# A change to a kernel

A Trainium2 kernel in Tile. Each change is traced through the code before it is run; then its result is given, and at the end why.

## The inputs

From the reference program:

~~~python
D_MODEL = 1024
BATCH = 1
SEQ = 256
DEPTH = 2
GRID_W = 64
CTX_LEN = 256
Q_BLOCK = 128
ROPE_BASE = 10000.0
NORM_EPS = 1e-6
SUBLN_EPS = 1e-5
A_HEADS = 4
A_DIM = 64
A_WIDTH = A_HEADS * 2 * A_DIM
A_COLS = 3 * A_WIDTH
B_HEADS = 4
B_NOPE = 64
B_ROPE = 32
B_VDIM = 64
B_Q_RANK = 192
B_KV_RANK = 128
B_WIDTH = B_HEADS * B_VDIM
B_COLS = B_Q_RANK + B_KV_RANK + B_ROPE
C_HEADS = 4
C_DIM = 64
C_WIDTH = C_HEADS * C_DIM
C_DECAY_LORA = 64
C_ICLR_LORA = 64
C_GATE_LORA = 128
C_GN_EPS = 64e-5
C_COLS = 3 * C_WIDTH + 2 * C_DECAY_LORA + 2 * C_ICLR_LORA + C_GATE_LORA
D_MIX = A_WIDTH + B_WIDTH + C_WIDTH
N_IN = A_COLS + B_COLS + C_COLS
IN_SPLITS = [A_COLS, A_COLS + B_COLS]
C_SPLITS = [int(s) for s in np.cumsum([C_WIDTH, C_WIDTH, C_WIDTH, C_DECAY_LORA, C_DECAY_LORA, C_ICLR_LORA, C_ICLR_LORA])]
D_FF = 256 * ((8 * D_MODEL // 3 + 255) // 256)
kernel_name = "hybrid_dit_diffattn_mla_rwkv7_block"
F32 = jnp.float32
~~~

The reference program's inputs, by name, type and shape:

~~~text
x: float32 [1, 256, 1024]
c: float32 [1, 1024]
ctx: float32 [1, 256, 1024]
c_ctx: float32 [1024]
ada_w: float32 [2, 1024, 6144]
ada_b: float32 [2, 6144]
mix_pre_g: float32 [2, 1024]
mix_post_g: float32 [2, 1024]
ffn_pre_g: float32 [2, 1024]
ffn_post_g: float32 [2, 1024]
w_in: float32 [2, 1024, 3040]
w_out: float32 [2, 1024, 1024]
lam_q1: float32 [2, 64]
lam_k1: float32 [2, 64]
lam_q2: float32 [2, 64]
lam_k2: float32 [2, 64]
a_subln_g: float32 [2, 128]
b_q_norm_g: float32 [2, 192]
b_w_q_up: float32 [2, 192, 384]
b_kv_norm_g: float32 [2, 128]
b_w_kv_up: float32 [2, 128, 512]
c_mu_prev: float32 [2, 1152]
c_mu_next: float32 [2, 1152]
c_w0: float32 [2, 2, 256]
c_w2: float32 [2, 2, 64, 256]
c_a0: float32 [2, 2, 256]
c_a2: float32 [2, 2, 64, 256]
c_g2: float32 [2, 128, 256]
c_k_k: float32 [2, 256]
c_k_a: float32 [2, 256]
c_r_k: float32 [2, 4, 64]
c_gn_g: float32 [2, 256]
c_gn_b: float32 [2, 256]
ffn_w_up: float32 [2, 1024, 5632]
ffn_conv_w: float32 [2, 3, 5632]
ffn_conv_b: float32 [2, 5632]
ffn_w_down: float32 [2, 2816, 1024]
~~~

## The kernel

This version passes the check below. Parts that the changes do not touch are left out, as marked.

~~~python
import math
from contextlib import ExitStack
import numpy as np
import concourse.bass as bass
import concourse.tile as tile
from concourse import mybir
from concourse._compat import with_exitstack
F32 = mybir.dt.float32
F32R = mybir.dt.float32r
I32 = mybir.dt.int32
AF = mybir.ActivationFunctionType
ALU = mybir.AluOpType
AX = mybir.AxisListType
PSUM = bass.MemoryType.PSUM
DRAM = bass.MemoryType.DRAM
P = 128
DM = 1024
KT = DM // P
SQ = 256
NL = 2
DFF = 2816
NFF = DFF // P
N_IN = 3040
EPS = 1e-6
SUBLN_EPS = 1e-5
GN_EPS = 64e-5
DECAY = math.exp(-0.5)
CTX, LAT = 0, 1
_PP = {}
# ... lines 30 to 37 left out
NPP = _n
_CC = {}
# ... lines 40 to 46 left out
NCC = _n
def _constants():
    c = np.zeros((P, NCC), np.float32)
    def put(name, a):
        lo, hi = _CC[name]
        c[: a.shape[0], lo:hi] = a
    p = np.arange(P)
    put("ident", np.eye(P, dtype=np.float32))
    put("ones2", (p[:, None] // 64 == p[None, :] // 64).astype(np.float32))
    put("scan", np.tile((np.arange(256) % 64 != 0).astype(np.float32), (P, 1)))
    s = (p % 64)[:, None]
    i = np.arange(64)[None, :]
    mask = np.concatenate([s < i, s <= i, s < i, s <= 63 - i], axis=1)
    put("mask", mask.astype(np.float32))
    h = ((p % 32) // 16)[:, None]
    put("par", (h == np.arange(2)[None, :]).astype(np.float32))
    rows = (np.arange(SQ) // 64).astype(np.float32)
    cols = (np.arange(SQ) % 64).astype(np.float32)
    for d, cn, sn in ((64, "cosa", "sina"), (32, "cosb", "sinb")):
        nf = d // 4
        inv = (np.float32(10000.0) ** (-np.arange(nf, dtype=np.float32) / np.float32(nf))).astype(np.float32)
        f = p % d
        axis, half, j = f // (2 * nf), (f % (2 * nf)) // nf, f % nf
        pos = np.where(axis[:, None] == 0, rows[None, :], cols[None, :])
        ang = (pos * inv[j][:, None]).astype(np.float32)
        put(cn, np.cos(ang).astype(np.float32))
        put(sn, np.sin(ang).astype(np.float32) * np.where(half == 0, -1.0, 1.0).astype(np.float32)[:, None])
    put("sel", (p[:, None] % 32 == np.arange(2)[None, :]).astype(np.float32))
    put("hsel", (p[:, None] // 64 == np.arange(2)[None, :]).astype(np.float32))
    return c
@with_exitstack
def tile_trunk(ctx: ExitStack, tc, A, out):
    nc = tc.nc
    sb = ctx.enter_context(tc.tile_pool(name="sb", bufs=1))
    psp = ctx.enter_context(tc.tile_pool(name="psp", bufs=1, space=PSUM))
    drp = ctx.enter_context(tc.tile_pool(name="drp", bufs=1, space=DRAM))
    uid = [0]
    def nm(s):
        uid[0] += 1
        return f"{s}_{uid[0]}"
    BUFS = dict(h=8, hc=4, hl=4, otc=4, otl=4, wrs=8, wrm=3, whm=3, wlm=3, wro=4, who=4, wlo=4, wra=6, wrf=3, whf=4, wlf=4, at=3, c4=14, d4=14, rk=4, xsc=1, xsd=1, xn=2, nf=4, dg=2, ar=2, gv=2, pa=6, oh=2, sh=2, ob=1, stc=2, std=2, xt=4, gt=2, qk=4, va=2, bm=3, lx=1, wx=1, vb=1, bq=3, pc=4)
    def T(tag, shape, dt=F32, pool=None):
        return sb.tile(shape, dt, tag=tag, name=nm(tag), bufs=BUFS[tag])
    PB = dict(g=2, acc=4, r=2)
    def PS(tag):
        return psp.tile([P, 512], F32, tag=tag, name=nm(tag), bufs=PB[tag])
    V, S, G, TE = nc.vector, nc.scalar, nc.gpsimd, nc.tensor
    RING = 4096 - (NCC + 2 * NPP + 16 + 256 + 1024 + 192 + 48 + 24)
    ILV = False
    PRE = 2
    TAIL_O = 4
    TAIL_F = 3
    LAG = 2
    LCH = 6
    ORD = 2
    NPER = 4096
    pers = sb.tile([P, NPER], F32, tag="pers", name="pers", bufs=1)
    poff = [0]
    def keep(n):
        poff[0] += n
        assert poff[0] <= NPER
        return pers[:, poff[0] - n : poff[0]]
    cst = keep(NCC)
    NFIRST = _CC["sel"][1]
    nc.sync.dma_start(out=cst[:, 0:NFIRST], in_=A["cst"][:, 0:NFIRST])
    def C(name):
        lo, hi = _CC[name]
        return cst[:, lo:hi]
    def after(ins, first):
        if first is not None:
            tc.add_manual_dep(
                ins.ins, first.ins.name,
                mybir.DependencyInfo(mybir.DependencyClass.Sync, mybir.DependencyReason.DATA), reason="late load",
            )
    ident = C("ident")
    pps = []
    for l in range(NL):
        pps.append(keep(NPP))
    nc.sync.dma_start(out=pps[0], in_=A["pp"][0])
    def PPc(l, name, i=None, n=None):
        lo, hi = _PP[name]
        if i is None:
            return pps[l][:, lo:hi]
        return pps[l][:, lo + i : lo + i + (n or 1)]
    x_t = [None] * 4
    x_dram = [drp.tile([P, DM], F32, tag=f"xd{i}", name=f"xd{i}") for i in range(4)]
    def load_x(j, first=False, late=None):
        x_t[j] = T("xt", [P, DM])
        if first:
            src = (A["ctx"] if j < 2 else A["x"])[0, (j % 2) * P : (j % 2 + 1) * P, :]
        else:
            src = x_dram[j]
        after(nc.sync.dma_start(out=x_t[j], in_=src), late)
    ring = keep(RING)
    rpos = [0]
    def tiny(n, dt=F32):
        if rpos[0] + n > RING:
            rpos[0] = 0
        rpos[0] += n
        return ring[:, rpos[0] - n : rpos[0]]
    def rsqrt(v, n):
        y, xh, t = tiny(n), tiny(n), tiny(n)
        V.tensor_scalar(y.bitcast(I32), v.bitcast(I32), -0.5, float(0x5F3759DF), ALU.mult, ALU.add)
        V.tensor_scalar(xh, v, -0.5, None, ALU.mult)
        for _ in range(3):
            V.tensor_tensor(t, y, xh, ALU.mult)
            V.tensor_tensor(t, t, y, ALU.mult)
            V.scalar_tensor_tensor(y, t, 1.5, y, ALU.add, ALU.mult)
        return y
    phase = ["s", None, 0]
    def split(full, tag, shape):
        h = T(tag[0], shape, F32R)
        lo = T(tag[1], shape, F32R)
        return h, lo
    def wload(src, a):
        ph = phase[0]
        raw = T("wr" + ph, [P, 1024])
        n = a * src.shape[-1]
        dma = nc.sync.dma_start(out=raw[:, :n].rearrange("p (a b) -> p a b", a=a), in_=src)
        if phase[2] < BUFS["wr" + ph]:
            after(dma, phase[1])
            phase[2] += 1
        return raw, ph
    def wgroup(src, a, b, loaded=None):
        n = a * b
        raw, ph = loaded or wload(src, a)
        h = T("wh" + ph, [P, 1024], F32R)
        lo = T("wl" + ph, [P, 1024], F32R)
        S.activation(h[:, :n], raw[:, :n], AF.Copy)
        V.tensor_tensor(lo[:, :n], raw[:, :n], h.bitcast(F32)[:, :n], ALU.subtract)
        return (
            h[:, :n].rearrange("p (a b) -> p a b", a=a),
            lo[:, :n].rearrange("p (a b) -> p a b", a=a),
        )
    def mm3(ps, lh, rh, start, stop):
        first = TE.matmul(ps, lh[0], rh[0], start=start, stop=False)
        TE.matmul(ps, lh[0], rh[1], start=False, stop=False)
        TE.matmul(ps, lh[1], rh[0], start=False, stop=stop)
        return first
    cc = keep(16).rearrange("p (k c) -> p k c", c=2)
    nc.sync.dma_start(out=cc, in_=A["cc"])
    ca = keep(256).rearrange("p (k c) -> p k c", c=32)
    G.memset(ca, 0.0)
    S.activation(ca[:, :, 0:2], cc, AF.Silu)
    gate_dram = {}
    mods = []
    for l in range(NL):
        mods.append(keep(96).rearrange("p (a b) -> p a b", b=2))
        for g in (2, 5):
            gate_dram[l, g] = drp.tile([2, DM], F32, tag=f"gate{l}{g}", name=f"gate{l}{g}")
    agate = [None, 0]
    saved_phase = [None]
    AT = dict(s="r", m="acc", f="g")
    def ada_chunk(l, ch):
        saved = list(phase)
        saved_phase[0] = phase[0]
        if phase[0] == "m":
            phase[:] = ["a"] + agate
        elif phase[0] == "f":
            phase[:] = ["a", None, 0]
        started = ada_cols(l, ch)
        if saved[0] == "m":
            agate[:] = phase[1:]
        phase[:] = saved
        return started
    def ada_cols(l, ch):
        part = ch // 2
        at = AT[saved_phase[0]]
# ... lines 215 to 226 left out
        rows, pg = rp[:, 0:512], rp[:, 512:1024]
        S.activation(rows, ps, AF.Copy)
        if part in (2, 5):
            half = ch % 2
            name = "mix_post_g" if part == 2 else "ffn_post_g"
            cs = slice(half * 512, half * 512 + 512)
            gb = T("ar", [P, DM])
# ... lines 234 to 236 left out
            TE.matmul(p2[0:2, :], C("sel"), rows, start=True, stop=True)
            V.tensor_tensor(pg[0:2, :], p2[0:2, :], gb[0:2, 0:512], ALU.add)
            V.tensor_tensor(pg[0:2, :], pg[0:2, :], gb[0:2, 512:1024], ALU.mult)
            nc.sync.dma_start(out=gate_dram[l, part][:, cs], in_=pg[0:2, :])
        else:
            p2 = PS(at)
            for j in range(4):
                TE.matmul(p2[:, 2 * j : 2 * j + 2], rows[:, j * P : (j + 1) * P], C("sel"), start=True, stop=True)
            V.tensor_tensor(mods[l][:, ch * 4 : ch * 4 + 4, :], p2[:, 0:8].rearrange("p (a b) -> p a b", b=2),
                            PPc(l, "adab", ch * 4, 4).rearrange("p (a b) -> p a b", b=1).to_broadcast((P, 4, 2)), ALU.add)
        return started
    def modulation(l, base, gname, s):
        col = 1 - s
        sc = tiny(2 * KT)
        V.scalar_tensor_tensor(
            sc[:, 0:KT], mods[l][:, (base + 1) * KT : (base + 2) * KT, col], 1.0, PPc(l, gname), ALU.add, ALU.mult
        )
        V.tensor_copy(sc[:, KT:], mods[l][:, base * KT : (base + 1) * KT, col])
        return sc
    def gate_tile(l, g, s, late):
        t = T("gt", [P, DM])
        after(nc.sync.dma_start(out=t, in_=gate_dram[l, g][1 - s].partition_broadcast(P)), late)
        return t
    def norm_stat(xt, dg):
        junk = T("xn", [P, DM])
        ss = tiny(1)
        S.activation(junk, xt, AF.Square, accum_out=ss)
        v = tiny(1)
        V.tensor_scalar(v, ss, 1.0 / DM, EPS, ALU.mult, ALU.add)
        V.tensor_scalar(dg, ident, rsqrt(v, 1), None, ALU.mult)
    def joint_h():
        hs = []
        for _ in range(KT // 2):
            h, lo = T("h", [P, 2, 512], F32R), T("h", [P, 2, 512], F32R)
            hs.append((h, lo, h.bitcast(F32)))
        return hs, [(hs[k // 2][0][:, k % 2], hs[k // 2][1][:, k % 2]) for k in range(KT)]
    def stream_h(tag):
        ts = [T(tag, [P, 4, SQ], F32R) for _ in range(KT // 2)]
        hs = [(t[:, 0:2], t[:, 2:4], t.bitcast(F32)[:, 0:2]) for t in ts]
        return hs, [(ts[k // 2][:, k % 2], ts[k // 2][:, 2 + k % 2]) for k in range(KT)]
    def norm_mod(hs, xts, dgs, sc, c0, tags):
        cs = slice(c0, c0 + SQ)
        for kp in range(KT // 2):
            ps = PS(tags[kp % len(tags)])
            full = T("nf", [P, 2, 512])
            for i in range(2):
                k = 2 * kp + i
                for j in range(2):
                    TE.matmul(ps[:, i * SQ + j * P : i * SQ + (j + 1) * P], xts[j][:, k * P : (k + 1) * P], dgs[j],
                              start=True, stop=True)
                S.activation(full[:, i, 0:SQ], ps[:, i * SQ : (i + 1) * SQ], AF.Identity,
                             bias=sc[:, KT + k : KT + k + 1], scale=sc[:, k : k + 1])
            h, lo, hf = hs[kp]
            V.tensor_copy(h[:, :, cs], full[:, :, 0:SQ])
            V.tensor_tensor(lo[:, :, cs], full[:, :, 0:SQ], hf[:, :, cs], ALU.subtract)
    def hsl(hk, lo, hi):
        return hk[0][:, lo:hi], hk[1][:, lo:hi]
    class Both:
        def __init__(self, joint=None, streams=None):
            self.joint, self.streams = joint, streams
        def tok(self, k, j):
            if self.joint:
                return hsl(self.joint[k], j * P, (j + 1) * P)
            return hsl(self.streams[j // 2][k], j % 2 * P, (j % 2 + 1) * P)
        def project(self, ps, wg, lo):
            if self.joint:
                parts = [(lo, 512, self.joint, lo)]
            else:
                parts = [(s * SQ, (s + 1) * SQ, self.streams[s], 0) for s in (CTX, LAT) if s * SQ >= lo]
            for c0, c1, hk, h0 in parts:
                for k in range(KT):
                    ins = mm3(ps[:, c0:c1], (wg[0][:, k, :], wg[1][:, k, :]), hsl(hk[k], h0, h0 + c1 - c0), k == 0, k == KT - 1)
            return ins
    def tap3(ps, o, n, wp, wc, wn, bias):
        if bias is None:
            S.activation(o[:, : n * SQ], ps[:, : n * SQ], AF.Identity, scale=wc)
        else:
            S.activation(o[:, : n * SQ], ps[:, : n * SQ], AF.Identity, scale=wc, bias=bias)
        p3 = ps[:, : n * SQ].rearrange("p (s t) -> p s t", t=SQ)
        o3 = o[:, : n * SQ].rearrange("p (s t) -> p s t", t=SQ)
        V.scalar_tensor_tensor(o3[:, :, 1:SQ], p3[:, :, 0 : SQ - 1], wp, o3[:, :, 1:SQ], ALU.mult, ALU.add)
        V.scalar_tensor_tensor(o3[:, :, 0 : SQ - 1], p3[:, :, 1:SQ], wn, o3[:, :, 0 : SQ - 1], ALU.mult, ALU.add)
    prms = [keep(24) for _ in range(NL)]
    sumsq = {(0, CTX): keep(8), (0, LAT): keep(8), (1, LAT): keep(8)}
    sbd = []
    for i in range(2):
        t = keep(512).rearrange("p (d e n) -> p d e n", d=4, e=2)
        G.memset(t, 0.0)
        sbd.append(t)
    def c_weights(l, m):
        c0 = 1888 + m * P
        return A["w_in"][l][:, c0 : c0 + P].rearrange("(k p) c -> p k c", p=P)
    def rwkv(l, lx, w2a2):
        w2, a2, g2 = w2a2[:, 0:256], w2a2[:, 256:512], lx[:, 512:768]
        after(nc.sync.dma_start(out=w2, in_=A["c_w2"][l].rearrange("d r c -> (d r) c")), phase[1])
        after(nc.sync.dma_start(out=a2, in_=A["c_a2"][l].rearrange("d r c -> (d r) c")), phase[1])
        after(nc.sync.dma_start(out=g2, in_=A["c_g2"][l]), phase[1])
        prm = prms[l]
        V.scalar_tensor_tensor(prm[:, 0:9], PPc(l, "mup"), -1.0, PPc(l, "mun"), ALU.mult, ALU.subtract)
        V.tensor_scalar(prm[:, 0:9], prm[:, 0:9], 1.0, None, ALU.add)
        V.tensor_scalar(prm[:, 9:17], pps[l][:, _PP["w0"][0] : _PP["a0"][1]], 0.5, None, ALU.mult)
        V.tensor_scalar(prm[:, 17:19], PPc(l, "ka"), 0.5, None, ALU.mult)
        V.tensor_scalar(prm[:, 19:21], PPc(l, "ka"), -0.5, 1.0, ALU.mult, ALU.add)
        wlal, kT, rT, vT = (T("rk", [P, 2, 512]) for _ in range(4))
        glT = lx[:, 0:512]
        dst = {0: rT[:, 0], 1: rT[:, 1], 2: kT[:, 0], 3: kT[:, 1], 4: vT[:, 0], 5: vT[:, 1],
               6: wlal[:, 0], 7: wlal[:, 1], 8: glT}
        def project(hk, ms, lo, hi, tag, loaded={}):
            n = hi - lo
            for m in ms:
                wg = wgroup(c_weights(l, m), KT, P, loaded.get(m))
                ps = PS(tag)
                for k in range(KT):
                    ins = mm3(ps[:, :n], (wg[0][:, k, :], wg[1][:, k, :]), hk[k], k == 0, k == KT - 1)
                tap3(ps, dst[m][:, lo:hi], n // SQ, PPc(l, "mup", m), prm[:, m : m + 1], PPc(l, "mun", m), None)
                if m == 6:
                    S.activation(wlal[:, 0, lo:hi], wlal[:, 0, lo:hi], AF.Tanh)
            return ins
        state = [None]
        def seq(s, tag, oT):
            state[0] = rwkv_seq(l, s, oT is not None, prm, w2, a2, g2, rT, kT, vT, wlal, glT, state[0], oT, tag)
        return project, seq
    chain = [None, None]
    def rwkv_seq(l, s, want, prm, w2, a2, g2, rT, kT, vT, wlal, glT, state, oT, rt):
        t0 = s * SQ
        c4 = "c4" if s == CTX else "d4"
        ts = slice(t0, t0 + SQ)
        cum = T(c4, [P, 4, SQ])
        ta = T(c4, [P, 4, SQ])
        for dsti, src, wmat, pc in ((cum, wlal[:, 0], w2, 9), (ta, wlal[:, 1], a2, 13)):
            for d in range(2):
                ps = PS(rt)
                rhs = src[d * 64 : (d + 1) * 64, ts]
                if d:
# ... lines 371 to 374 left out
                for pr in range(2):
                    pd = pr * 2 + d
                    S.activation(dsti[:, pd, :], ps[:, pr * SQ : (pr + 1) * SQ], AF.Tanh, scale=0.5,
                                 bias=prm[:, pc + pd : pc + pd + 1])
        V.tensor_scalar(cum, cum, 0.5, 0.5, ALU.mult, ALU.add)
        for pd in range(4):
            V.tensor_tensor_scan(cum[:, pd, :], C("scan"), cum[:, pd, :], 0.0, ALU.mult, ALU.add)
        Pd = T(c4, [P, 4, SQ])
        iP = T(c4, [P, 4, SQ])
        S.activation(Pd, cum, AF.Exp, scale=-DECAY)
        S.activation(iP, cum, AF.Exp, scale=DECAY)
        PC = tiny(16)
# ... lines 387 to 389 left out
        for pr in range(2):
            S.activation(ksq[:, pr, :], kT[:, pr, ts], AF.Square, scale=PPc(l, "kk", pr))
        psn = PS(rt)
        for j in range(2):
            for pr in range(2):
# ... lines 395 to 400 left out
        V.tensor_copy(rne, rn.rearrange("p (j h o) -> p j h o", j=2, o=1).to_broadcast((P, 2, 4, 64)))
        psk = PS(rt)
        for pr in range(2):
            for j in range(2):
# ... lines 405 to 408 left out
        for pr in range(2):
            V.scalar_tensor_tensor(kk[:, pr, :], kT[:, pr, ts], PPc(l, "kk", pr), psk[:, pr * SQ : (pr + 1) * SQ],
                                   ALU.mult, ALU.mult)
        AR = [T(c4, [P, 2, 4, 2, 64]) for _ in range(2)]
        BK = [T(c4, [P, 2, 4, 2, 64]) for _ in range(2)]
        kd = cum
        for pr in range(2):
            S.activation(kd[:, 2 * pr : 2 * pr + 2, :], ta[:, 2 * pr : 2 * pr + 2, :], AF.Identity,
                         scale=prm[:, 17 + pr : 18 + pr], bias=prm[:, 19 + pr : 20 + pr])
        def rev(ap, d):
            return ap[:, ::-1] if d else ap
        def rev3(ap, d):
            return ap[:, :, ::-1] if d else ap
        for d in range(2):
            V.tensor_tensor(kd[:, d::2, :], kd[:, d::2, :], rev3(kT[:, :, ts], d), ALU.mult)
            V.scalar_tensor_tensor(ta[:, d::2, :], ta[:, d::2, :], 1.0, rev3(kk, d), ALU.add, ALU.mult)
        for pr in range(2):
            p2 = slice(2 * pr, 2 * pr + 2)
# ... lines 427 to 431 left out
            for d in range(2):
                pd = 2 * pr + d
                kv = rev(kk[:, pr, :], d).rearrange("p (c i) -> p c i", i=64)
                pv = Pd[:, pd, :].rearrange("p (c i) -> p c i", i=64)
                V.tensor_tensor(AR[pr][:, d, :, 0, 1:64], kv[:, :, 1:64], pv[:, :, 0:63], ALU.mult)
                V.tensor_copy(AR[pr][:, d, :, 0, 0:1], kv[:, :, 0:1])
                if want:
                    rr = rT[:, pr, ts].rearrange("p (c i) -> p c i", i=64)
                    pw = pv
                    if d:
                        rr = rr[:, ::-1, :]
                        pw = pw[:, :, ::-1]
                    V.tensor_tensor(AR[pr][:, d, :, 1, :], rr, pw, ALU.mult)
        if want:
            m = ksq
            V.tensor_tensor(m, kd[:, 0::2, :], kd[:, 1::2, :][:, :, ::-1], ALU.add)
            pb = PS(rt)
            for pr in range(2):
                V.scalar_tensor_tensor(m[:, pr, :], rT[:, pr, ts], PPc(l, "rk", pr), m[:, pr, :], ALU.mult, ALU.mult)
                TE.matmul(pb[:, pr * SQ : (pr + 1) * SQ], C("ones2"), m[:, pr, :], start=True, stop=True)
            V.tensor_tensor(bv, pb.rearrange("p (a b) -> p a b", a=2), vT[:, :, ts], ALU.mult)
        SC = []
# ... lines 454 to 456 left out
        mask4 = C("mask").rearrange("p (r d n) -> p r d n", r=1, d=2)
        ncol = 128 if want else 64
        for c in range(4):
            sc = T(c4, [P, 4, 2, P])
            pe, po = PS(rt), PS(rt)
            for pr in range(2):
                for d in range(2):
                    cs = slice((2 * pr + d) * P, (2 * pr + d) * P + ncol)
                    ar = AR[pr][:, d, c].rearrange("p b i -> p (b i)")[:, 0:ncol]
                    bk = BK[pr][:, d, c].rearrange("p b i -> p (b i)")
                    TE.matmul(pe[:, cs], bk[0:64, :], ar[0:64, :], start=True, stop=True)
                    TE.matmul(po[0:64, cs], bk[64:128, 64:128], ar[64:128, :], start=True, stop=True)
                    TE.matmul(po[64:128, cs], bk[64:128, 0:64], ar[64:128, :], start=True, stop=True)
            for eo, ps in enumerate((pe, po)):
                V.tensor_tensor(sc[:, :, eo, 0:ncol].rearrange("p (r d) n -> p r d n", r=2),
                                ps.rearrange("p (r d n) -> p r d n", r=2, d=2)[:, :, :, 0:ncol],
                                mask4[:, :, :, 0:ncol].to_broadcast((P, 2, 2, ncol)), ALU.mult)
            for q in range(4):
                r0 = q * 32
                b0 = (q % 2) * 32
                S.activation(AB[r0 : r0 + 32, c * 4 : c * 4 + 4, :], sc[r0 : r0 + 32, :, q // 2, b0 : b0 + 32], AF.Copy)
            SC.append(sc)
        bkT = []
        for c2 in range(2):
            bt = T(c4, [P, 2, 4, 2, 64])
            pe, po = PS(rt), PS(rt)
            pe3, po3 = (x.rearrange("p (c d n) -> p c d n", c=2, d=4) for x in (pe, po))
            for ci in range(2):
                c = c2 * 2 + ci
                for pr in range(2):
                    for d in range(2):
                        pd = 2 * pr + d
                        bk = BK[pr][:, d, c].rearrange("p b i -> p (b i)")
                        TE.transpose(pe3[:, ci, pd, :], bk[0:64, :], ident[0:64, 0:64])
                        TE.transpose(po3[0:64, ci, pd, :], bk[64:128, 64:128], ident[64:128, 64:128])
                        TE.matmul(po3[64:128, ci, pd, :], bk[64:128, 0:64], ident[64:128, 64:128], start=True, stop=True)
            S.activation(bt[:, :, :, 0, :], pe3, AF.Copy)
            S.activation(bt[:, :, :, 1, :], po3, AF.Copy)
            bkT.append(bt)
        AL = T(c4, [P, 32, 32])
        t0_ins = V.transpose(AL, AB.rearrange("p (o u) t -> p t o u", o=1).to_broadcast((P, 32, 2, 16)))
        tln = T(c4, [P, 2, 512])
        TL = tln[:, 0].rearrange("p (a b) -> p a b", a=32)
# ... lines 500 to 503 left out
        for si in range(31):
# ... lines 505 to 507 left out
            V.tensor_tensor(t3, AL[:, si + 1 :, si : si + 1].to_broadcast((P, n, w)),
                            TL[:, si : si + 1, 0:w].to_broadcast((P, n, w)), ALU.mult)
            V.tensor_tensor(TL[:, si + 1 :, 0:w], TL[:, si + 1 :, 0:w], t3, ALU.add)
        Tn = tln[:, 1].rearrange("p (m h u) -> p m h u", m=16, h=2)
        V.transpose(Tn.rearrange("p m h u -> p m (h u)"), TL.rearrange("p t m -> p m t"))
        TT = T(c4, [P, 16, 64])
# ... lines 514 to 517 left out
        G.memset(TT[96:128, :, 0:32], 0.0)
        pz = PS(rt).rearrange("p (u j) -> p u j", u=16)
        for c in range(4):
            for pd in range(4):
                u = c * 4 + pd
                for eo in range(2):
                    r0 = eo * 64
                    TE.matmul(pz[r0 + 32 : r0 + 64, u, :], SC[c][r0 : r0 + 32, pd, eo, 32:64],
                              Tn[r0 : r0 + 32, :, :, u].rearrange("p m h -> p (m h)"), start=True, stop=True)
        V.tensor_copy(zs[32:64], pz[32:64])
        S.activation(zs[96:128], pz[96:128], AF.Copy)
        pt = PS(rt).rearrange("p (u j) -> p u j", u=16)
        for u in range(16):
            for eo in range(2):
                r0 = eo * 64
                TE.matmul(pt[r0 : r0 + 32, u, :], zs[r0 + 32 : r0 + 64, u, :], TT[r0 + 32 : r0 + 64, u, 32:64],
                          start=True, stop=True)
        V.tensor_copy(TT[0:32, :, 32:64], pt[0:32])
        S.activation(TT[64:96, :, 32:64], pt[64:96], AF.Copy)
        vy = T(c4, [P, 2, 2, SQ])
        vR = vy[:, 0]
        xst = T("xs" + c4[0], [P, 2, 2, 4, 64])
        V.tensor_copy(vR, vT[:, :, ts][:, :, ::-1])
        if want:
            Y = [vy[:, 1, 0], vy[:, 1, 1]]
        for c in range(4):
            sc = SC[c]
            V.tensor_copy(sc[0:64, 0:2, 0, 0:64], AR[0][0:64, :, c, 0, :])
            V.tensor_copy(sc[0:64, 2:4, 0, 0:64], AR[1][0:64, :, c, 0, :])
            V.tensor_copy(sc[64:128, 0:2, 1, 0:64], AR[0][64:128, :, c, 0, :])
            V.tensor_copy(sc[64:128, 2:4, 1, 0:64], AR[1][64:128, :, c, 0, :])
            suv = T("st" + c4[0], [P, 2, 4, 2, 64])
            SV, UV = suv[:, 0], suv[:, 1]
            pv = PS(rt).rearrange("p (d n) -> p d n", n=64)
            for pr in range(2):
                for d in range(2):
                    src = vR[:, pr, c * 64 : (c + 1) * 64] if d else vT[:, pr, t0 + c * 64 : t0 + (c + 1) * 64]
                    TE.matmul(pv[64:128, 2 * pr + d, :], src[0:64, :], ident[0:64, 0:64], start=True, stop=True)
                    TE.transpose(pv[0:64, 2 * pr + d, :], src[64:128, :], ident[64:128, 64:128])
            for W_ in (SV, UV):
                S.activation(W_[64:128, :, 0, :], pv[64:128, 0:4, :], AF.Copy)
                S.activation(W_[0:64, :, 1, :], pv[0:64, 0:4, :], AF.Copy)
            if state is None:
                after(G.memset(SV[0:64, :, 0, :], 0.0), t0_ins)
                after(G.memset(SV[64:128, :, 1, :], 0.0), t0_ins)
                zero = True
            else:
                V.tensor_copy(SV[0:64, :, 0, :], state[0:64])
                V.tensor_copy(SV[64:128, :, 1, :], state[64:128])
                zero = False
                if want:
                    SB = sbd[c % 2]
                    G.tensor_copy(SB[0:64, :, 0, :], state[0:64])
                    G.tensor_copy(SB[64:128, :, 1, :], state[64:128])
            px = PS(rt).rearrange("p (d n) -> p d n", n=64)
            for pd in range(4):
                for eo in range(2):
                    chain[s] = TE.matmul(px[eo * 64 : eo * 64 + 64, pd, :], sc[:, pd, eo, 0:64], SV[:, pd, eo, :],
                              start=True, stop=True)
            xs, st2 = xst[:, c % 2, 0], xst[:, c % 2, 1]
            V.tensor_copy(xs, px[:, 0:4, :])
            pu = PS(rt).rearrange("p (d n) -> p d n", n=64)
            for pd in range(4):
                for eo in range(2):
                    r0 = eo * 64
                    TE.matmul(pu[r0 : r0 + 64, pd, :], TT[r0 : r0 + 64, c * 4 + pd, :], xs[r0 : r0 + 64, pd, :],
                              start=True, stop=True)
            V.tensor_copy(UV[0:64, :, 0, :], pu[0:64, 0:4, :])
            S.activation(UV[64:128, :, 1, :], pu[64:128, 0:4, :], AF.Copy)
            pdl = PS(rt).rearrange("p (d n) -> p d n", n=64)
            for pd in range(4):
                for eo in range(2):
                    r0 = eo * 64
                    TE.matmul(pdl[r0 : r0 + 64, pd, :], bkT[c // 2][:, c % 2, pd, eo, :], UV[:, pd, eo, :],
                              start=True, stop=True)
            grown = pdl[:, 0:4, :]
            if not zero:
                V.tensor_tensor(st2, grown, state, ALU.add)
                grown = st2
            V.tensor_tensor(st2, grown, PC[:, c * 4 : c * 4 + 4].rearrange("p (d o) -> p d o", o=1).to_broadcast((P, 4, 64)),
                            ALU.mult)
            state = st2
            if want:
                py = PS(rt).rearrange("p (d n) -> p d n", n=64)
                for d in range(2):
                    n = 3 - c if d else c
                    r0 = 64 * (n % 2)
                    for pr in range(2):
                        pd = 2 * pr + d
                        if not zero:
                            TE.matmul(py[r0 : r0 + 64, 2 * pr : 2 * pr + 2, :], AR[pr][:, d, c, 1, :],
                                      SB[:, pd, :, :], start=True, stop=False)
                        for eo in range(2):
                            TE.matmul(py[r0 : r0 + 64, 2 * pr + eo, :], sc[:, pd, eo, 64:128], UV[:, pd, eo, :],
                                      start=zero, stop=zero or eo == 1)
                    yo = Y[n // 2][r0 : r0 + 64, :].rearrange("p (h n) -> p h n", n=64)
                    if c < 2:
                        V.tensor_copy(yo, py[r0 : r0 + 64, 0:4, :])
                    else:
                        V.tensor_tensor(yo, yo, py[r0 : r0 + 64, 0:4, :], ALU.add)
        if not want:
            return state
        pyn = PS(rt)
        for j in range(2):
            st = tiny(24)
            mv = tiny(8)
            for h in range(4):
                V.bn_stats(st[:, 6 * h : 6 * h + 6], Y[j][:, h * 64 : (h + 1) * 64])
                V.bn_aggr(mv[:, 2 * h : 2 * h + 2], st[:, 6 * h : 6 * h + 6])
            v = tiny(4)
            V.tensor_scalar(v, mv[:, 1::2], GN_EPS, None, ALU.add)
            r = rsqrt(v, 4)
            y3 = Y[j].rearrange("p (h n) -> p h n", n=64)
            V.tensor_tensor(y3, y3, mv[:, 0::2].rearrange("p (h o) -> p h o", o=1).to_broadcast((P, 4, 64)), ALU.subtract)
            V.tensor_tensor(y3, y3, r.rearrange("p (h o) -> p h o", o=1).to_broadcast((P, 4, 64)), ALU.mult)
            for pr in range(2):
                TE.transpose(pyn[:, pr * SQ + j * P : pr * SQ + (j + 1) * P], Y[j][:, pr * P : (pr + 1) * P], ident)
        fin = T(c4, [P, 4, SQ])
        sg = fin[:, 0]
        S.activation(sg, glT[:, ts], AF.Tanh, scale=0.5)
        V.tensor_scalar(sg, sg, 0.5, 0.5, ALU.mult, ALU.add)
        pg = PS(rt)
        for pr in range(2):
            TE.matmul(pg[:, pr * SQ : (pr + 1) * SQ], g2[:, pr * P : (pr + 1) * P], sg, start=True, stop=True)
        for pr in range(2):
            yc = fin[:, 1 + pr]
            S.activation(yc, pyn[:, pr * SQ : (pr + 1) * SQ], AF.Identity, scale=PPc(l, "gng", pr), bias=PPc(l, "gnb", pr))
            V.tensor_tensor(yc, yc, bv[:, pr, :], ALU.add)
            V.tensor_tensor(yc, yc, pg[:, pr * SQ : (pr + 1) * SQ], ALU.mult)
            o_split(oT, 6 + pr, 0, SQ, yc)
        return state
    def o_split(oT, k, lo, n, full):
        h, lo_, hf = oT[0][k // 2]
        k2 = k % 2
        V.tensor_copy(h[:, k2, lo : lo + n], full)
        V.tensor_tensor(lo_[:, k2, lo : lo + n], full, hf[:, k2, lo : lo + n], ALU.subtract)
    def o_split2(oT, kp, full):
        h, lo_, hf = oT[0][kp]
        V.tensor_copy(h, full)
        V.tensor_tensor(lo_, full, hf, ALU.subtract)
    SWA = [(i + 16) % 32 for i in range(32)]
    SWB = [i ^ 8 for i in range(32)]
    def rope(o, ps, rows, cos, sin, mask, scale=1.0):
        st = T("sh", [P, 4, 256])
        sh, t = st[:, 0], st[:, 1]
        V.stream_shuffle(sh[rows], ps, mask)
        if scale == 1.0:
            V.tensor_tensor(sh[rows], sh[rows], sin[rows], ALU.mult)
            V.tensor_tensor(t[rows], ps, cos[rows], ALU.mult)
        else:
            V.scalar_tensor_tensor(sh[rows], sh[rows], scale, sin[rows], ALU.mult, ALU.mult)
            V.scalar_tensor_tensor(t[rows], ps, scale, cos[rows], ALU.mult, ALU.mult)
        V.tensor_tensor(o, t[rows], sh[rows], ALU.add)
    def expsm(ps, nk, pr_, sm):
        m = tiny(1)
        V.tensor_reduce(m, ps[:, :nk], axis=AX.X, op=ALU.max, negate=True)
        S.activation(pr_[:, :nk], ps[:, :nk], AF.Exp, bias=m, accum_out=sm)
    def pv(prob, pT, nk, vtiles, rs, o, width, pvt):
        nb = nk // P
        pt = PS(pvt)
        for b in range(nb):
            TE.transpose(pt[:, b * P : (b + 1) * P], prob[:, b * P : (b + 1) * P], ident)
        S.activation(pT[:, :nk], pt[:, :nk], AF.Copy)
        po = PS(pvt)
        for b in range(nb):
            TE.matmul(po[:, :width], pT[:, b * P : (b + 1) * P], vtiles[b], start=(b == 0), stop=(b == nb - 1))
        S.activation(o, po[:, :width], AF.Copy, scale=rs)
    def qtiles(s):
        return [(0, 256, 0), (128, 256, 128)] if s == CTX else [(256, 512, 0), (384, 512, 128)]
    def mla(l, h, bm):
        wq0, wq1, wkv = bm[2][:, 0:384], bm[2][:, 384:768], bm[1][:, 512:1024]
        after(nc.sync.dma_start(out=wq0, in_=A["b_w_q_up"][l, 0:128, :]), phase[1])
        after(nc.sync.dma_start(out=wq1[0:64, :], in_=A["b_w_q_up"][l, 128:192, :]), phase[1])
        after(nc.sync.dma_start(out=wkv, in_=A["b_w_kv_up"][l]), phase[1])
        q0 = 0 if l == 0 else SQ
        pss = [PS("acc") for _ in range(4)]
        for kk in range(4):
            wg = wgroup(A["w_in"][l][kk * 256 : (kk + 1) * 256, 1536:1888].rearrange("(k p) c -> p k c", p=P), 2, 352)
            for k in range(2):
                k8 = kk * 2 + k
                for j in range(4):
                    c0 = 192 if (l and j < 2) else 0
                    mm3(pss[j][:, c0:352], h.tok(k8, j), (wg[0][:, k, c0:], wg[1][:, k, c0:]),
                        k8 == 0, k8 == 7)
# ... lines 702 to 705 left out
        for j in range(4):
            ps = pss[j]
            hasq = not (l and j < 2)
            if j % 2 == 0:
                tk2 = T("pa", [P, 2, 512])
# ... lines 711 to 716 left out
            if hasq:
                V.tensor_scalar(v[:, 0:1], ss[:, 0:1], 1.0 / 192, EPS, ALU.mult, ALU.add)
            V.tensor_scalar(v[:, 1:2], ss[:, 1:2], 1.0 / 128, EPS, ALU.mult, ALU.add)
            if hasq:
                r = rsqrt(v, 2)
                r0, r1 = r[:, 0:1], r[:, 1:2]
                V.tensor_scalar(tk[:, 0:192], ps[:, 0:192], r0, None, ALU.mult)
            else:
                r1 = rsqrt(v[:, 1:2], 1)
            V.tensor_scalar(tk[:, 192:320], ps[:, 192:320], r1, None, ALU.mult)
            V.tensor_copy(tk[:, 320:352], ps[:, 320:352])
            toks.append(tk)
            pt = PS("acc")
            if hasq:
# ... lines 731 to 740 left out
        R = slice(64, 96)
# ... lines 742 to 750 left out
    def mla_attn(l, D, oTs, tag):
        wq0, wq1, wkv, cq0, cq1, ckv, krT, vt = (D[x] for x in ("wq0", "wq1", "wkv", "cq0", "cq1", "ckv", "krT", "vt"))
        q0 = 0 if l == 0 else SQ
        R = slice(64, 96)
        cosb, sinb = C("cosb"), C("sinb")
        obt = T("ob", [P, 4, 256])
        ss = [s for s in (CTX, LAT) if oTs[s]]
        def head(h):
            ps = PS("g")
            TE.matmul(ps[0:96, q0:512], wq0[:, h * 96 : (h + 1) * 96], cq0[:, q0:512], start=True, stop=False)
            TE.matmul(ps[0:96, q0:512], wq1[0:64, h * 96 : (h + 1) * 96], cq1[0:64, q0:512], start=False, stop=True)
            qk = T("bq", [P, 2, 512])
            qT, kT_ = qk[:, 0], qk[:, 1]
            S.activation(qT[0:96, q0:512], ps[0:96, q0:512], AF.Copy)
            rope(qT[R, SQ:512], ps[R, SQ:512], R, cosb, sinb, SWB)
            pk = PS("g")
            TE.matmul(pk[0:64, :], wkv[:, h * 128 : h * 128 + 64], ckv, start=True, stop=True)
            S.activation(kT_[0:64, :], pk[0:64, :], AF.Copy)
            V.tensor_copy(kT_[R, :], krT[R, :])
            for s in ss:
                for i, (qc, nk, oc) in enumerate(qtiles(s)):
                    pa = T("pa", [P, 2, 512])
                    ps = PS("g")
# ... lines 774 to 780 left out
        def end():
            for s in ss:
                pt = PS(tag)
                for pr in range(2):
                    for i in range(2):
                        TE.transpose(pt[:, pr * SQ + i * P : pr * SQ + (i + 1) * P],
                                     obt[:, s * 2 + i, pr * P : (pr + 1) * P], ident)
                o_split2(oTs[s], 2, pt.rearrange("p (a b) -> p a b", a=2))
        return head, end
    def diff_head(l):
# ... lines 791 to 799 left out
        V.tensor_tensor(nlam, el[:, 1:2], el[:, 0:1], ALU.subtract)
        V.tensor_scalar(nlam, nlam, -lam_init, None, ALU.add)
        gsub = prms[l][:, 22:23]
        V.tensor_scalar(gsub, PPc(l, "sub"), 1.0 - lam_init, None, ALU.mult)
        return nlam, gsub
    def diff_v(l, h):
        pss = [PS("acc") for _ in range(4)]
        for kk in range(4):
            wg = wgroup(A["w_in"][l][kk * 256 : (kk + 1) * 256, 1024:1536].rearrange("(k p) c -> p k c", p=P), 2, 512)
            for k in range(2):
                k8 = kk * 2 + k
                for j in range(4):
                    mm3(pss[j], h.tok(k8, j), (wg[0][:, k, :], wg[1][:, k, :]), k8 == 0, k8 == 7)
        vt = [T("va", [P, 2, 512]) for _ in range(2)]
        for j in range(4):
            S.activation(vt[j // 2][:, j % 2], pss[j], AF.Copy)
        return vt
    def diff_qk(l, hh, h):
        cosa, sina = C("cosa"), C("sina")
        qk = T("qk", [P, 2, 512])
        for i, (c0, lo) in enumerate(((512 + h * P, 0), (h * P, 0 if l == 0 else SQ))):
            scale = 0.125 if i else 1.0
            wg = wgroup(A["w_in"][l][:, c0 : c0 + P].rearrange("(k p) c -> p k c", p=P), KT, P)
            ps = PS("g")
            agate[:] = [hh.project(ps, wg, lo), 0]
            t = qk[:, i]
            if lo == 0:
                S.activation(t[:, 0:SQ], ps[:, 0:SQ], AF.Copy, scale=scale)
            rope(t[:, SQ:512], ps[:, SQ:512], slice(0, P), cosa, sina, SWA, scale)
        return qk[:, 0], qk[:, 1]
    def diff_attn(l, vt, lam, s, oT, tag):
# ... lines 831 to 833 left out
        def head(h, kT_, qT):
            started = None
            for qi, (qc, nk, oc) in enumerate(qtiles(s)):
                pa = T("pa", [P, 2, 512])
                pr, sm = [pa[:, 0], pa[:, 1]], tiny(5)
                for i in range(2):
                    r = slice(i * 64, i * 64 + 64)
                    ps = PS("g")
                    ins = TE.matmul(ps[:, :nk], qT[r, qc : qc + P], kT_[r, :nk], start=True, stop=True)
                    started = started or ins
                    expsm(ps, nk, pr[i], sm[:, i : i + 1])
                V.reciprocal(sm[:, 2:4], sm[:, 0:2])
                cf = sm[:, 4:5]
                V.scalar_tensor_tensor(cf, sm[:, 0:1], nlam, sm[:, 3:4], ALU.mult, ALU.mult)
                V.scalar_tensor_tensor(pr[0][:, :nk], pr[1][:, :nk], cf, pr[0][:, :nk], ALU.mult, ALU.add)
                o = oh[:, h * 2 + qi]
                pv(pr[0], pr[1], nk, [vt[b // 2][:, b % 2, h * P : (h + 1) * P] for b in range(nk // P)], sm[:, 2:3], o, P, tag)
                S.activation(pr[0][:, 0:P], o, AF.Square, accum_out=ss[:, h * 2 + qi : h * 2 + qi + 1])
            return started
        def end():
            v = tiny(8)
            V.tensor_scalar(v, ss, 1.0 / P, SUBLN_EPS, ALU.mult, ALU.add)
            r = rsqrt(v, 8)
            V.tensor_tensor(oh, oh, r.rearrange("p (h o) -> p h o", o=1).to_broadcast((P, 8, P)), ALU.mult)
            for kp in range(2):
                pt = PS(tag)
                for j in range(4):
                    TE.transpose(pt[:, j * P : (j + 1) * P], oh[:, kp * 4 + j], ident)
                pa = T("pa", [P, 2, 512])
                S.activation(pa[:, 0], pt, AF.Identity, scale=gsub)
                o_split2(oT, kp, pa[:, 0].rearrange("p (a b) -> p a b", a=2))
        return head, end
    def residual(t, ssq, x):
        v = tiny(1)
        V.tensor_tensor(v, ssq[:, 0:1], ssq[:, 1:2], ALU.add)
        V.tensor_scalar(v, v, 1.0 / DM, EPS, ALU.mult, ALU.add)
        V.scalar_tensor_tensor(x, t, rsqrt(v, 1), x, ALU.mult, ALU.add)
    def finish(ps, pc, ssq, half, gate):
        cs = slice(half * 512, half * 512 + 512)
        junk = T("xn", [P, DM])
        S.activation(junk[:, 0:512], ps, AF.Square, accum_out=ssq[:, half : half + 1])
        V.tensor_tensor(pc[:, cs], ps, gate[:, cs], ALU.mult)
    def w_out(l, oT, tag, gate):
# ... lines 877 to 879 left out
        for half in range(2):
# ... lines 881 to 883 left out
            for kp in range(KT // 2):
                wg = wgroup(A["w_out"][l][kp * 256 : (kp + 1) * 256, cs].rearrange("(k p) c -> p k c", p=P), 2, 512)
                groups.extend((kp * 2 + i, wg, i) for i in range(2))
                if kp * 2 + 2 <= KT - TAIL_O:
                    for k, g_, i in groups:
                        for j in range(2):
                            ins = mm3(pss[j], hsl(oT[1][k], j * P, (j + 1) * P), (g_[0][:, i, :], g_[1][:, i, :]), k == 0, k == KT - 1)
                            started = started or ins
                    groups = []
            for j in range(2):
                for k, g_, i in groups:
                    ins = mm3(pss[j], hsl(oT[1][k], j * P, (j + 1) * P), (g_[0][:, i, :], g_[1][:, i, :]), k == 0, k == KT - 1)
                    started = started or ins
                finish(pss[j], pcs[j], ssq[j], half, gate)
        return started, pcs, ssq
    def ffn(l, hk, gate, fill):
# ... lines 900 to 903 left out
        def second(k, wg, js):
            for j, half in js:
                h, lo = acts[k]
                mm3(acc[j][half], (h[:, j * P : (j + 1) * P], lo[:, j * P : (j + 1) * P]),
                    (wg[0][:, 0, half * 512 : half * 512 + 512], wg[1][:, 0, half * 512 : half * 512 + 512]), k == 0, k == NFF - 1)
        quads = [(j, half) for j in range(2) for half in range(2)]
        def push(k):
            wg = wgroup(A["ffn_w_down"][l][k * P : (k + 1) * P, :].rearrange("(k p) c -> p k c", p=P), 1, DM)
            if k < NFF - TAIL_F:
                second(k, wg, quads)
            else:
                held.append((k, wg))
        for i in range(NFF):
            if i % 2 == 0:
# ... lines 918 to 920 left out
            g, v = gv[:, i % 2 * 2], gv[:, i % 2 * 2 + 1]
            for gi, m in enumerate((i, NFF + i)):
                wg = wgroup(A["ffn_w_up"][l][:, m * P : (m + 1) * P].rearrange("(k p) c -> p k c", p=P), KT, P)
                for k in range(KT):
                    ins = mm3(ps[:, gi * SQ : (gi + 1) * SQ], (wg[0][:, k, :], wg[1][:, k, :]), hk[k], k == 0, k == KT - 1)
                tap3(ps[:, gi * SQ : (gi + 1) * SQ], (g, v)[gi], 1, PPc(l, "cw0", m), PPc(l, "cw1", m), PPc(l, "cw2", m),
                     PPc(l, "cb", m))
            marks.append(ins)
            S.activation(g, g, AF.Silu)
            V.tensor_tensor(g, g, v, ALU.mult)
# ... lines 931 to 949 left out
    def fill(n=1):
        for _ in range(n):
            if queue:
                ada_chunk(*queue.pop(0))
    def nofill():
        pass
    def close(s, pcs, ssq, norm=True):
        dg = T("dg", [P, 8, P]) if norm else None
        for j in range(2):
            residual(pcs[j], ssq[j], x_t[2 * s + j])
            if norm:
                norm_stat(x_t[2 * s + j], dg[:, j])
        return dg
    def normed(l, s, dg, base, gname, tag, tags):
        sc = modulation(l, base, gname, s)
        hs, hk = stream_h(tag)
        norm_mod(hs, x_t[2 * s : 2 * s + 2], (dg[:, 0], dg[:, 1]), sc, 0, tags)
        return hk
# ... lines 968 to 1121 left out
_INS = ["x", "ctx", "ada_w", "ada_b", "mix_post_g", "ffn_post_g", "w_in", "w_out", "b_w_q_up", "b_w_kv_up",
# ... lines 1123 to 1126 left out
    def cols(a, n):
        return np.ascontiguousarray(np.reshape(a, (n, P)).T)
    pp = z((NL, P, NPP), np.float32)
    def put(l, name, a):
        lo, hi = _PP[name]
        pp[l, : a.shape[0], lo:hi] = a
# ... lines 1133 to 1149 left out
        lo, _ = _PP["bq"]
# ... lines 1151 to 1153 left out
        lo, _ = _PP["lam"]
# ... lines 1155 to 1165 left out
def kernel(**inputs):
# ... lines 1167 to 1170 left out
    for name, a in _arrays(inputs).items():
        arrays[f"in_{name}_dram"] = a
        aps[name] = nc.dram_tensor(f"in_{name}_dram", a.shape, F32, kind="ExternalInput").ap()
    out = nc.dram_tensor("out_0_dram", (1, SQ, DM), F32, kind="ExternalOutput").ap()
# ... lines 1175 to 1179 left out
~~~

## The check

Each version is built for the chip and then run in the instruction-level simulator with its race detector on. The run must end, and the outputs must be finite and agree with the reference within bounds. A version can fail by a data race, a semaphore race, a deadlock, NaN or inf, wrong values, a read of memory that it has not written, or a refusal by the build. The simulator fills memory that was never written with NaN and refuses most reads of bytes that still belong to an earlier tile. Tile gives a tile its slot at its first write; tiles of one tag take their slots in the order in which the code first writes them, while other ready work may be reordered; a deadlock over slots is found when the kernel is built.

## Change 1, to the kernel above

~~~diff
--- before.py
+++ after.py
@@ -91,7 +91,8 @@
     def PS(tag):
         return psp.tile([P, 512], F32, tag=tag, name=nm(tag), bufs=PB[tag])
     V, S, G, TE = nc.vector, nc.scalar, nc.gpsimd, nc.tensor
-    RING = 4096 - (NCC + 2 * NPP + 16 + 256 + 1024 + 192 + 48 + 24)
+    NPER = 4096
+    RING = NPER - (NCC + 2 * NPP + 16 + 256 + 192 + 48 + 24)
     ILV = False
     PRE = 2
     TAIL_O = 4
@@ -99,7 +100,6 @@
     LAG = 2
     LCH = 6
     ORD = 2
-    NPER = 4096
     pers = sb.tile([P, NPER], F32, tag="pers", name="pers", bufs=1)
     poff = [0]
     def keep(n):
@@ -318,11 +318,6 @@
         V.scalar_tensor_tensor(o3[:, :, 0 : SQ - 1], p3[:, :, 1:SQ], wn, o3[:, :, 0 : SQ - 1], ALU.mult, ALU.add)
     prms = [keep(24) for _ in range(NL)]
     sumsq = {(0, CTX): keep(8), (0, LAT): keep(8), (1, LAT): keep(8)}
-    sbd = []
-    for i in range(2):
-        t = keep(512).rearrange("p (d e n) -> p d e n", d=4, e=2)
-        G.memset(t, 0.0)
-        sbd.append(t)
     def c_weights(l, m):
         c0 = 1888 + m * P
         return A["w_in"][l][:, c0 : c0 + P].rearrange("(k p) c -> p k c", p=P)
@@ -565,10 +560,6 @@
                 V.tensor_copy(SV[0:64, :, 0, :], state[0:64])
                 V.tensor_copy(SV[64:128, :, 1, :], state[64:128])
                 zero = False
-                if want:
-                    SB = sbd[c % 2]
-                    G.tensor_copy(SB[0:64, :, 0, :], state[0:64])
-                    G.tensor_copy(SB[64:128, :, 1, :], state[64:128])
             px = PS(rt).rearrange("p (d n) -> p d n", n=64)
             for pd in range(4):
                 for eo in range(2):
@@ -598,23 +589,23 @@
                             ALU.mult)
             state = st2
             if want:
-                py = PS(rt).rearrange("p (d n) -> p d n", n=64)
+                pys = [PS(rt).rearrange("p (d n) -> p d n", n=64) for _ in range(2)]
                 for d in range(2):
                     n = 3 - c if d else c
                     r0 = 64 * (n % 2)
-                    for pr in range(2):
-                        pd = 2 * pr + d
-                        if not zero:
-                            TE.matmul(py[r0 : r0 + 64, 2 * pr : 2 * pr + 2, :], AR[pr][:, d, c, 1, :],
-                                      SB[:, pd, :, :], start=True, stop=False)
-                        for eo in range(2):
-                            TE.matmul(py[r0 : r0 + 64, 2 * pr + eo, :], sc[:, pd, eo, 64:128], UV[:, pd, eo, :],
-                                      start=zero, stop=zero or eo == 1)
-                    yo = Y[n // 2][r0 : r0 + 64, :].rearrange("p (h n) -> p h n", n=64)
-                    if c < 2:
-                        V.tensor_copy(yo, py[r0 : r0 + 64, 0:4, :])
-                    else:
-                        V.tensor_tensor(yo, yo, py[r0 : r0 + 64, 0:4, :], ALU.add)
+                    yo = Y[n // 2][r0 : r0 + 64, :].rearrange("p (h e n) -> p h e n", e=2, n=64)
+                    for eo, py in enumerate(pys):
+                        e0 = eo * 64
+                        for pr in range(2):
+                            pd = 2 * pr + d
+                            if not zero:
+                                TE.matmul(py[r0 : r0 + 64, pr, :], AR[pr][e0 : e0 + 64, d, c, 1, :], SV[e0 : e0 + 64, pd, eo, :],
+                                          start=True, stop=False)
+                            TE.matmul(py[r0 : r0 + 64, pr, :], sc[:, pd, eo, 64:128], UV[:, pd, eo, :], start=zero, stop=True)
+                        if c < 2:
+                            S.activation(yo[:, :, eo, :], py[r0 : r0 + 64, 0:2, :], AF.Copy)
+                        else:
+                            V.tensor_tensor(yo[:, :, eo, :], yo[:, :, eo, :], py[r0 : r0 + 64, 0:2, :], ALU.add)
         if not want:
             return state
         pyn = PS(rt)
~~~

### Trace

1. Hunks in order.
 - `NPER` moves up and `RING = NPER - (...)` loses the 1024 term. Touches the column map of `pers`.
 - The later `NPER = 4096` goes.
 - `sbd`, two `keep(512)` tiles and their `G.memset`, goes.
 - `SB = sbd[c % 2]` and two `G.tensor_copy` go.
 - The `py` block now has two PSUM tiles `pys`, one per `eo`. The state product has K = 64 and reads `SV`. For `c < 2`, evacuation moves from `V.tensor_copy` to `S.activation`; the views of `Y` change.

2. Column map. The `keep` calls printed are NCC, 2·NPP, RING, 16, 256, 2·96 = 192, 2·24 = 48 and 3·8 = 24. The old sum also had 2·512 = 1024 and came to exactly 4096, so no unseen `keep` fits. The new sum is again exactly 4096: RING grows by the 1024 columns that `sbd` gave up. `pers` keeps its size, so SBUF use does not change. `NPER` is assigned before both `RING` and the tile.

3. Could a longer ring break `tiny`? A slot is reused only after about RING further columns, so a longer ring keeps each value longer. One danger is the reverse: a read of a partly written `tiny` that formerly met finite leftovers after a wrap would now meet memory that was never written. In the printed users, `rsqrt` writes `y`, `xh` and `t` before reading them, `norm_stat` writes `ss` by `accum_out`, `bn_stats` and `bn_aggr` fill `st` and `mv` per head, and `mla` without `hasq` takes only `v[:, 1:2]`. In `diff_attn.end`, `ss` has 8 columns, filled by `ss[:, h * 2 + qi : ...]` over 4 heads and 2 tiles. The setup lines of `diff_head` and `diff_attn` are left out and are not guessed at.

4. Removed `sbd`. Its only printed readers were `SB[:, pd, :, :]` in the old matmul. The removed copies read `state` on GpSimd. The remaining readers of `state` are the `SV` copies and the `st2` add, both on VectorE and tracked by Tile. The name `SB` no longer occurs in the printed code.

5. Is `SV` the same data as `SB`? `SB[0:64, :, 0]` was `state[0:64]`, `SB[64:128, :, 1]` was `state[64:128]`, and the rest was zero. In `SV` the other two blocks hold v: `W_[64:128, :, 0, :]` and `W_[0:64, :, 1, :]`. A K = 128 product would include v. The new slice is `SV[e0 : e0 + 64, pd, eo, :]`: for `eo = 0`, partitions 0-63 of block 0, and for `eo = 1`, partitions 64-127 of block 1. Both are exactly the state blocks, written under `state is not None`, the same branch that sets `zero = False`. The dropped half multiplied zeros, so the sum is unchanged.

6. Is `SV` still alive and unmodified at that read? After `px` nothing writes `SV`; the later writes go to `UV`. `suv` has two buffers, and `UV` in the same tile is read by the `py` matmuls already, so its lifetime hardly changes. The incoming `state` has been copied into `SV` and is not read through `st2` by this matmul.

7. Operands. The stationary `AR[pr][e0 : e0 + 64, d, c, 1, :]` is [64, 64]; the moving `SV` slice is [64, 64]; both start at partition 0 or 64. The output `py[r0 : r0 + 64, pr, :]` is [64, 64], with r0 0 or 64. `AR[..., 1, :]` is written for all 128 partitions under `want`.

8. Trips.
 - CTX, c = 0, state None: `zero` is True, so only the K = 128 product runs with start and stop. d = 0 has n = 0, r0 = 0; d = 1 has n = 3, r0 = 64.
 - c = 1: n = 1, r0 = 64; n = 2, r0 = 0. The four 64-row halves of `Y[0]` and `Y[1]` are now written once.
 - c = 2: n = 2 and n = 1 add. c = 3: n = 3 and n = 0 add.
 - LAT with a handed-over state has `zero` False at c = 0, and the copy still writes first.

 Every half is set before it is added to.

9. Head columns. Old head index was `2 * pr + eo`, column (2·pr + eo)·64. The new view "p (h e n)" with e = 2 puts pr in h and eo in e, the same column. `yo[:, :, eo, :]` and `py[r0 : r0 + 64, 0:2, :]` are both [64, 2, 64].

10. Accumulation bits. In one bank and d, the order is pr = 0 start, pr = 0 add, pr = 1 start, pr = 1 add. The second start clears bits for the whole bank over the two quadrants of r0, as the Trainium skill's PSUM page states, but pr = 0 is already complete and its data stays. The K = 64 start sets the same columns and quadrants that the K = 128 matmul adds onto. d = 1 uses the other two quadrants, since c and 3 - c have opposite parity. Sums hold.

11. Do row tiles collide? The PSUM page reports an error for different row tiles into one bank and quadrant. The rows-0-63 and rows-64-127 products go to different tiles, `pys[0]` and `pys[1]`. Within `pys[1]`, K = 64 on rows 64-127 is followed by K = 128 on all rows. These share row groups 64-127, so they are not disjoint tiles able to run side by side, and the TensorE page says MATMULs start and complete in program order. The page's measured case is within one tiling mode; this mixture is not named there. In the passing code `mla_attn` accumulates K = 128 then K = 64 into one bank, though with the lower rows.

12. Bank sharing with readers. ScalarE or VectorE reads `py` for d = 0 before d = 1 writes other quadrants of that bank. Tile serialises any same-bank pair of different engines within one tile, and the quadrants differ anyway.

13. Slots with two buffers, the smallest PSUM count. First writes run pv, px, pu, pdl, py0, py1, next pv. py0 needs pu released: its readers fill `UV`. py1 needs pdl released: its readers produce `st2`, independent of `py`. Both tiles stay open through d = 1, and no third tile is requested meanwhile. Next pv follows py0's last read, next px py1's. After c = 3, `pyn` and `pg` take the two slots. The earlier `pe, po` pair already held two tiles of `rt`, so two were available. No cycle appears.

14. Engine rules. ScalarE reads PSUM and writes SBUF in fp32. The VectorE add has one PSUM and one SBUF input, on equal partitions. Both are legal.

15. Forecast: no fault follows from the printed lines. The riskiest new access is the K = 64 matmul on rows 64-127 opening `pys[1]` before the K = 128 add; shared rows and in-order completion close it, and `SV[e0 : e0 + 64, pd, eo, :]` excludes the v blocks. A pass is expected.

Verdict before the run: it passes the check (chance of passing: 86 in 100).

### Result

The version passed the check.

## Why change 1 passed

A near version failed with a data race:

~~~text
PsumBankConflict: PSUM bank conflict (core 0): PE WRITE(r_194_1429) and the earlier PE WRITE(r_194_1429) both use PSUM bank 1, partitions 64-95, and nothing orders them: the earlier instruction is PE instruction #864 and engine PE is only synchronized with PE instructions through #852. PSUM collision: two Tensor Engine matmuls from different row tiles (stationary operands at SBUF partitions 0 and 64, tiling mode 64x64) write the same PSUM bank quadrant (partitions 64-127 and 64-127) without ordering. The PE array runs different row tiles of one tiling mode concurrently; on trn2 this is NRT error 1004 (PSUM_COLLISION) at 4 or more fp32 columns per matmul and silently wrong sums at 1-2 columns [cut]
~~~

From that version to this one:

~~~diff
--- before.py
+++ after.py
@@ -590,22 +590,21 @@
             state = st2
             if want:
-                py = PS(rt).rearrange("p (d n) -> p d n", n=64)
+                pys = [PS(rt).rearrange("p (d n) -> p d n", n=64) for _ in range(2)]
                 for d in range(2):
                     n = 3 - c if d else c
                     r0 = 64 * (n % 2)
-                    for pr in range(2):
-                        pd = 2 * pr + d
-                        for eo in range(2):
-                            e0 = eo * 64
+                    yo = Y[n // 2][r0 : r0 + 64, :].rearrange("p (h e n) -> p h e n", e=2, n=64)
+                    for eo, py in enumerate(pys):
+                        e0 = eo * 64
+                        for pr in range(2):
+                            pd = 2 * pr + d
                             if not zero:
-                                TE.matmul(py[r0 : r0 + 64, 2 * pr + eo, :], AR[pr][e0 : e0 + 64, d, c, 1, :],
-                                          SV[e0 : e0 + 64, pd, eo, :], start=True, stop=False)
-                            TE.matmul(py[r0 : r0 + 64, 2 * pr + eo, :], sc[:, pd, eo, 64:128], UV[:, pd, eo, :],
-                                      start=zero, stop=True)
-                    yo = Y[n // 2][r0 : r0 + 64, :].rearrange("p (h n) -> p h n", n=64)
-                    if c < 2:
-                        V.tensor_copy(yo, py[r0 : r0 + 64, 0:4, :])
-                    else:
-                        V.tensor_tensor(yo, yo, py[r0 : r0 + 64, 0:4, :], ALU.add)
+                                TE.matmul(py[r0 : r0 + 64, pr, :], AR[pr][e0 : e0 + 64, d, c, 1, :], SV[e0 : e0 + 64, pd, eo, :],
+                                          start=True, stop=False)
+                            TE.matmul(py[r0 : r0 + 64, pr, :], sc[:, pd, eo, 64:128], UV[:, pd, eo, :], start=zero, stop=True)
+                        if c < 2:
+                            S.activation(yo[:, :, eo, :], py[r0 : r0 + 64, 0:2, :], AF.Copy)
+                        else:
+                            V.tensor_tensor(yo[:, :, eo, :], yo[:, :, eo, :], py[r0 : r0 + 64, 0:2, :], ALU.add)
         if not want:
             return state
~~~

The place where this could most easily break is the new K = 64 product. Its stationary operand, `AR[pr][e0 : e0 + 64, d, c, 1, :]`, starts at SBUF partition 0 for `eo = 0` and 64 for `eo = 1`, so the two are different row tiles with a 64-column output.

In the near version both wrote one `py`, at `py[r0 : r0 + 64, 2 * pr + eo, :]`: same bank, same quadrants, different columns. The message names exactly that: "stationary operands at SBUF partitions 0 and 64, tiling mode 64x64", one bank quadrant, nothing ordering them. The rule is on the PSUM skill page too: row tiles of one tiling mode must not write one bank × quadrant at the same time, and it is left to software to keep them apart.

Here `pys = [PS(rt)... for _ in range(2)]` and `for eo, py in enumerate(pys)` give each row tile its own bank, since PSUM tiles are padded to a bank. Within one bank the K = 64 products all use the same rows, and the K = 128 product spans all rows, a different tiling mode; the checker accepted that mixture. The data are also right: `SV[e0 : e0 + 64, pd, eo, :]` takes only the state blocks, so dropping the zeros of `sbd` changes no sum.

The trace in hindsight. The forecast was right. Step 11 decided it: the two row tiles go to `pys[0]` and `pys[1]`.

Step 13 holds: it takes two buffers as the smallest count, which `PB = dict(g=2, acc=4, r=2)` bears out, and its order of first writes is right.

Step 11 leans on "MATMULs start and complete in program order", which does not order writes of different row tiles; the near version's message shows that. The shared rows, which step 15 names again, are not shown to order anything either: in the near version a K = 128 product over all rows stood between any two K = 64 products with different rows, and the message still says that nothing orders them. The better reason in step 11 is that the K = 64 and K = 128 products are not of one tiling mode, which is what the message speaks of. The pass settles that doubt for the checker only; the chip was not run. Step 3 left unseen setup lines open, and the finite result closes them.

To carry over. When a matmul is cut to half the contraction rows, check the start partitions of its operands against every other matmul into the same PSUM bank and quadrant: row tiles at partitions 0 and 64 of one tiling mode that write one bank and quadrant need separate PSUM tiles, or a wait or an explicit drain between them, because TensorE queue order does not separate them.
